# A change to a kernel

A Trainium2 kernel in raw Bass. Each change is traced through the code before it is run; then its result is given, and at the end why.

## The inputs

From the reference program:

~~~python
D_MODEL = 1024
BATCH = 1
SEQ = 512
DEPTH = 1
DEC_BATCH = 8
DEC_SEQ = 4
PAST_LEN = 256
PAGE_SIZE = 128
N_META = 16
EPS = 1e-6
D_FF = 2816
NH_M = 4
DH_M = D_MODEL // NH_M
D_M = NH_M * DH_M
CONV_W = 4
CHUNK_M = 64
NH_D = 8
DH_D = D_MODEL // (2 * NH_D)
DK_D = 2 * DH_D
DV_D = 2 * DH_D
D_D = NH_D * DV_D
ROT_DIM = DH_D // 4
ROPE_THETA = 500000.0
Q_BLOCK = 128
IN_WIDTHS = (D_M, D_M, NH_M, NH_M, NH_D * DK_D, NH_D * DK_D, D_D, D_MODEL, D_MODEL)
N_IN = sum(IN_WIDTHS)
kernel_name = "mlstm_diffattn_gated_hybrid_step"
~~~

The reference program's inputs, by name, type and shape:

~~~text
x_prompt: float32 [1, 512, 1024]
x_sample: float32 [8, 4, 1024]
cache_k: float32 [1, 20, 128, 8, 128]
cache_v: float32 [1, 20, 128, 8, 128]
page_table: int32 [8, 2]
state_C: float32 [1, 8, 4, 256, 256]
state_n: float32 [1, 8, 4, 256]
state_m: float32 [1, 8, 4]
state_conv: float32 [1, 8, 3, 1024]
meta_tokens: float32 [16, 1024]
ffn1_norm: float32 [1, 1024]
ffn1_w_gate: float32 [1, 1024, 2816]
ffn1_w_up: float32 [1, 1024, 2816]
ffn1_w_down: float32 [1, 2816, 1024]
mix_norm: float32 [1, 1024]
w_in: float32 [1, 1024, 7176]
conv_w: float32 [1, 4, 1024]
conv_b: float32 [1, 1024]
w_mq: float32 [1, 4, 256, 256]
w_mk: float32 [1, 4, 256, 256]
w_mv: float32 [1, 4, 256, 256]
b_igate: float32 [1, 4]
b_fgate: float32 [1, 4]
mlstm_norm: float32 [1, 4, 256]
lambda_q1: float32 [1, 64]
lambda_k1: float32 [1, 64]
lambda_q2: float32 [1, 64]
lambda_k2: float32 [1, 64]
subln: float32 [1, 128]
w_proj_a: float32 [1, 1024, 1024]
w_proj_b: float32 [1, 1024, 1024]
w_out: float32 [1, 1024, 1024]
ffn2_norm: float32 [1, 1024]
ffn2_w_gate: float32 [1, 1024, 2816]
ffn2_w_up: float32 [1, 1024, 2816]
ffn2_w_down: float32 [1, 2816, 1024]
final_norm: float32 [1024]
~~~

## The kernel

This version passes the check below. Parts that the changes do not touch are left out, as marked.

~~~python
from contextlib import ExitStack
import numpy as np
import concourse.bass as bass
from concourse import mybir
D = 1024
SEQ, NMETA, NB, DSEQ = 512, 16, 8, 4
PAST, PAGE = 256, 128
DFF = 2816
HM, DHM = 4, 256
HD, DHD = 8, 64
ROT, THETA = 16, 500000.0
EPS = 1e-6
LAMBDA_INIT = 0.2
NP_ = SEQ + NMETA
NS = NB * DSEQ
T = NP_ + NS
H2 = T // 2
DT = D // 128
FT = DFF // 128
KD = FT // 2
N_POOL = NB * (PAST // PAGE) * 5 // 4
OFF_XM, OFF_OM, OFF_GATE = 0, D, 2 * D
OFF_QKV = 2 * D + 2 * HM
OFF_GA = OFF_QKV + 3 * D
# ... lines 25 to 37 stand in the diff
C_M0 = C_SA + 16
C_M1 = C_M0 + 1
C_EPS = C_M1 + 1
# ... lines 41 to 46 left out
C_N = C_LNE + 1
# ... lines 48 to 53 left out
def constants():
# ... lines 55 to 64 left out
    pos = np.concatenate([np.arange(NP_), np.tile(PAST + np.arange(DSEQ), NB)]).astype(np.float32)
    freq = (np.float32(THETA) ** (-np.arange(half, dtype=np.float32) / np.float32(half))).astype(np.float32)
    ang = pos[None, :] * freq[:, None]
    c[:, C_COS:C_COS + T] = 1.0
    for base in (0, 64):
        for o in (0, half):
# ... lines 71 to 77 stand in the diff
    r = np.arange(128)
    w = np.full((128, 60), NEG)
    for k in range(DSEQ):
        w[:, 28 + k] = np.where(k <= r % DSEQ, 0.0, NEG)
    c[:, C_WM:C_WM + 60] = w
    own = r[r % 32 < 8]
    c[own, C_SA + (own // 32) * DSEQ + own % DSEQ] = 1.0
# ... lines 85 to 95 left out
def build(nc, ins, outs, const_ap):
# ... lines 97 to 103 left out
    with ctx:
        cursor = [16512]
        def at(name, shape, dt, offset=None):
            size = int(np.prod(shape[1:])) * 4
            if offset is None:
                offset = cursor[0]
                cursor[0] += (size + 31) // 32 * 32
            return nc.alloc_sbuf_tensor_at(name, shape, dt, offset=offset)
        X = at("X", [128, DT, T], f32)
        xn0 = cursor[0]
        xn_hi = at("xn_hi", [128, DT, T], f32r)
        xn_lo = at("xn_lo", [128, DT, T], f32r)
        slots = cursor[0]
# ... lines 117 to 120 left out
        con = at("con", [128, C_N], f32)
        ones = at("ones", [128, 128], f32)
# ... lines 123 to 125 left out
        rstd = at("rstd", [128, T], f32)
        small = at("small", [128, 64], f32)
        R = cursor[0]
# ... lines 129 to 140 left out
        RQ = R + EXT * DT * 4 + TB4
        E = at("E", [128, DT, EXT], f32, R)
        cc = at("cc", [128, DT, T], f32, R + EXT * DT * 4)
        qm = at("qm", [128, DT, T], f32, RQ)
        km = at("km", [128, DT, T], f32, RQ + TB4)
        RV = RQ + 2 * TB4
        vtok = at("vtok", [128, 6, D], f32, RV)
        RW = RV + 6 * D * 4
        rows = at("rows", [HM, 5, T], f32, RW)
        ktok = at("ktok", [128, 6, D], f32, R)
        P6 = [at(f"P6{i}", [128, 1392], f32, o) for i, o in enumerate((R + 6 * D * 4, slots + 3 * KD * 128 * 4))]
        tC = at("tC", [128, 2, T], f32, R + 6 * D * 4 + 5568)
        small2 = at("small2", [128, 448], f32, RW + 5 * T * 4)
        page_sb = at("page_sb", [1, 16], i32, RW + 5 * T * 4 + 1792)
        rn = at("rn", [128, T], f32, RW + 5 * T * 4 + 1792 + 64)
        REND = 229344
        acc = at("acc", [128, T], f32, RW + 2048)
        sq = at("sq", [128, T], f32, RW + 2048 + T * 4)
        rh = at("rh", [128, T], f32, RW + 2048 + 2 * T * 4)
        junk = at("junk", [112, 5, D], f32, R + FT * T * 4)
        dg = at("dg", [112, 5, 112], f32, RW + 2048 + 2 * T * 4)
        assert R + 2 * FT * T * 4 <= RW + 2048
        gw = at("gw", [128, DT, 36], f32, RQ)
        gw_hi = at("gw_hi", [128, DT, 36], f32r, RQ + 1152)
        gw_lo = at("gw_lo", [128, DT, 36], f32r, RQ + 2304)
        sconv = at("sconv", [24, D], f32, RQ + 4096)
        cvt = at("cvt", [128, DT, 27], f32, slots + 24576)
# ... lines 168 to 173 stand in the diff
        assert slots + 32768 + 1024 <= slots_end
        kwb = at("kwb", [128, 2, DHM], f32, R + 6 * D * 4)
        qs2 = at("qs2", [128, DT, 2, NS], f32, R + 6 * D * 4 + 2048)
        nst = at("nst", [NB, HM, DHM], f32, R + 6 * D * 4 + 4096)
        assert R + 6 * D * 4 + 8192 <= RQ
        cpo = rstd[:, 0:2 * DHM].rearrange("p (a k) -> p a k", a=2)
        iqs = tA[:, 0:256]
        npo = tA[:, 256:512]
        hm_hi = at("hm_hi", [128, DT, T], f32r, R)
        hm_lo = at("hm_lo", [128, DT, T], f32r, R + TB4)
        M = at("M", [128, DT, T], f32, RQ + TB4)
        fac4 = at("fac4", [128, HM, T], f32, RQ + TB4)
        nsq = at("nsq", [128, T], f32, slots + 5 * KD * 128 * 4)
        tM = at("tM", [128, T], f32, R + 6 * D * 4 + 8192)
        assert R + 6 * D * 4 + 8192 + T * 4 <= RQ
        ofac = at("ofac", [128, HD, T], f32, RV)
        assert HD * T <= 6 * D
        qkv = at("qkv", [128, 3 * DT, T], f32, R)
        assert R + 3 * TB4 <= RQ + TB4
        Pat = [at(f"Pat{i}", [128, 2, NP_], f32, R + 2 * TB4 + 2 * NP_ * 4 * i) for i in range(4)]
        q4 = at("q4", [128, HD, 32], f32, R + 2 * TB4 + 8 * NP_ * 4)
        assert 8 * NP_ * 4 + HD * 32 * 4 <= TB4
# ... lines 196 to 216 left out
        ps = ctx.enter_context(nc.psum_tensor("ps", [128, 8, 512], f32))
# ... lines 218 to 238 left out
        nqs = tB[:, 0:256].rearrange("p (i s) -> p i s", i=DT)
        inter = tB[:, 256:512].rearrange("p (i s) -> p i s", i=DT)
        ident = con[:, C_ID:C_ID + 128]
        def sem(name):
            return ctx.enter_context(nc.semaphore(name))
# ... lines 244 to 249 left out
        evac = [sem(f"evac{s}") for s in range(2)]
        tile_hi, tile_lo, om_prod = sem("tile_hi"), sem("tile_lo"), sem("om_prod")
# ... lines 252 to 264 left out
        def two_tiles(name, n, w, off, c0=0):
# ... lines 266 to 269 left out
        p_om = two_tiles("om", DT // 2, win, OFF_OM, NMETA)
# ... lines 271 to 273 left out
        p_a = Phase("pa", DT, DT, (win, ins["w_proj_a"][0]), 128, (OFF_GA, 0), c0=NMETA)
# ... lines 275 to 293 left out
        def split_hi(act, p, j, s):
            act.wait_ge(loaded[s], (j + p.before) * 16)
            act.wait_ge(mm_done[s], j + p.before)
            act.activation(w_hi[s][:, 0:p.nk, :], raw[s][:, 0:p.nk, :], ACT.Copy).then_inc(hi_done[s], 1)
        def split_lo(v, p, j, s):
            v.wait_ge(hi_done[s], j + p.before)
            v.tensor_tensor(w_lo[s][:, 0:p.nk, :], raw[s][:, 0:p.nk, :],
                            w_hi[s][:, 0:p.nk, :].bitcast(f32), ALU.subtract).then_inc(lo_done[s], 1)
        def first_product(pe, p, r, s, ks):
            pe.wait_ge(evac[s], p.ev0)
# ... lines 304 to 313 left out
        def product(pe, p, j, s, bank, x_hi, x_lo, k0=0, first=True, last=True, tiles=None, tile_at=None):
            pe.wait_ge(lo_done[s], j + (p.before + 1))
            for half in range(2):
                cols = slice(p.c0 + half * p.half, p.c0 + (half + 1) * p.half)
                for k in range(p.nk):
                    if tiles is not None and half == 0:
                        pe.wait_ge(tiles, k + 1 if tile_at is None else tile_at(k0 + k))
                    for a, (w, x) in enumerate(((w_hi, x_hi), (w_hi, x_lo), (w_lo, x_hi))):
                        mm = pe.matmul(ps[:, bank + half, 0:p.half], w[s][:, k, :], x[:, k0 + k, cols],
                                       start=first and k == 0 and a == 0,
                                       stop=last and k == p.nk - 1 and a == 2)
            mm.then_inc(mm_done[s], 1)
        def two(bank, p=up1):
# ... lines 327 to 337 left out
        def begin(eng, name):
            for s in (pe_stage, act_stage, dve_stage):
                eng.wait_ge(s, STAGES.index(name))
# ... lines 341 to 361 left out
        def ring_bank(n):
            return 2 * (n % 4)
# ... lines 364 to 395 left out
        stored = sem("stored")
        st_state = [sem(f"st_state{i}") for i in range(3)]
# ... lines 398 to 404 stand in the diff
        ss_ready, r0_ready, dg_ready = sem("ss_ready"), sem("r0_ready"), sem("dg_ready")
        lam_full, sx_full = sem("lam_full"), sem("sx_full")
# ... lines 407 to 420 left out
        iqs_ready, ib_full, ip_ready = sem("iqs_ready"), sem("ib_full"), sem("ip_ready")
        fill_full, fill_done = sem("fill_full"), sem("fill_done")
        bM_full, bM_ready, bm_full, bm_ready = sem("bM_full"), sem("bM_ready"), sem("bm_full"), sem("bm_ready")
        wt_ready, we_ready, om_gated = sem("wt_ready"), sem("we_ready"), sem("om_gated")
        sc_full, p_ready, num_full, sqh_ready = sem("sc_full"), sem("p_ready"), sem("num_full"), sem("sqh_ready")
        ssh_full, u_ready, ln_ready, fac_ready, hm_ready = (sem("ssh_full"), sem("u_ready"), sem("ln_ready"),
                                                            sem("fac_ready"), sem("hm_ready"))
# ... lines 428 to 435 left out
        osb_ready, ob_full, ob_ready = sem("osb_ready"), sem("ob_full"), sem("ob_ready")
        osq_ready, ofac_ready, on_ready, ohi_ready = sem("osq_ready"), sem("ofac_ready"), sem("on_ready"), sem("ohi_ready")
# ... lines 438 to 443 stand in the diff
                ITEMS.append((h, i))
                if h % 4 == 0 and i == 1:
# ... lines 446 to 458 left out
        def _(sp):
            xp = ins["x_prompt"][0]
            sp.dma_start(con[:, 0:128], const_ap[:, 0:128]).then_inc(in_id, 16)
# ... lines 462 to 474 left out
            sp.dma_start(con[:, 128:C_N], const_ap[:, 128:C_N]).then_inc(in_c, 16)
# ... lines 476 to 500 left out
            def load_state(n):
                h, b = pairs[n]
                quad = n // 4
                if quad >= 3:
                    sp.wait_ge(st_state[quad % 3], 64 * (quad // 3))
# ... lines 506 to 536 left out
            for n in range(len(pairs)):
                h, b = pairs[n]
                sp.wait_ge(c_new, n + 1)
                sp.dma_start(C_sample[0, b, h].rearrange("(v p) k -> p v k", p=128),
                             Cb[:, n % 12, :, :]).then_inc(st_state[n // 4 % 3], 16)
# ... lines 542 to 553 left out
            for i, quads in enumerate((3, 3, 2)):
                sp.wait_ge(st_state[i], 64 * quads)
# ... lines 556 to 607 left out
        def _(pe):
# ... lines 609 to 620 left out
            def first(p, r):
# ... lines 622 to 624 left out
            def up(p):
                def body(j, _q, _jn):
                    pe.wait_ge(evac[0], j + p.ev0)
                    product(pe, p, j, 0, 0, xn_hi, xn_lo)
                    pe.wait_ge(evac[1], j + p.ev0)
                    product(pe, p, j, 1, 2, xn_hi, xn_lo)
                loop(pe, p, body, first=1)
            def down_tile(p, u, j, e, tiles=None):
                at_ = None if tiles is None else lambda k: u.lo0 + k + 1
                pe.wait_ge(evac[e], j + p.ev0)
# ... lines 635 to 663 left out
            def pair(p, xs_, first=0):
                def body(j, _q, _jn):
                    for s in range(2):
                        pe.wait_ge(evac[s], j + p.ev0)
                        product(pe, p, j, s, 2 * s, *xs_[s])
                loop(pe, p, body, first=first)
            xn = (xn_hi, xn_lo)
# ... lines 671 to 679 left out
            transpose(ps[:, ring_bank(0), 0:G_N], vecs[:, :], G_N).then_inc(ring_full, 1)
# ... lines 681 to 715 left out
            pe.matmul(ps[:, 6, 0:1], ones[0:1, :], lam2[:, 2:3], start=True, stop=True).then_inc(lam_full, 1)
            pe.wait_ge(glo, 1)
            pe.wait_ge(rn_ready, 2)
            for half in range(2):
                cols = slice(half * H2, (half + 1) * H2)
                for k in range(DT):
                    for a, (w, x) in enumerate(((gw_hi, xn_hi), (gw_hi, xn_lo), (gw_lo, xn_hi))):
# ... lines 723 to 725 left out
            end(pe, pe_stage)
            begin(pe, "project")
# ... lines 728 to 740 stand in the diff
                ring_free(pe, pj("cv", 0))
                pe.wait_ge(cv_ready, 2)
                transpose8(pj("cv", 0), lambda i: cvt[:, i, :], 27)
            def gate_cols():
# ... lines 745 to 747 left out
                for blk, (t0, nt) in enumerate(BLOCKS):
                    for w, r in enumerate((1, 0)):
                        if blk == 5:
                            for c in range(4):
# ... lines 752 to 757 stand in the diff
                    mm = pe.matmul(ps[:, ring_bank(n) + 1, 32 * h:32 * h + 32],
                                   con[0:HM, C_SEL + 128 * h:C_SEL + 128 * h + 128], wrow, start=True, stop=True)
# ... lines 760 to 849 left out
            def back_q(n):
                pe.wait_ge(iqs_ready, n + 1)
                pe.wait_ge(fill_done, min(n + 1, 4))
                if n >= 1:
                    pe.wait_ge(ip_ready, n)
# ... lines 855 to 857 left out
            def fill(n):
                kind = FILLS[n]
                if n >= 1:
                    pe.wait_ge(ip_ready, n)
# ... lines 862 to 865 left out
                elif kind == "nf":
                    for blk in range(5):
                        nt = BLOCKS[blk][1]
                        for j in range(HM):
                            mm = pe.matmul(ps[32 * j:32 * j + 32, 7, 0:DHM], ones[0:nt, 0:32],
                                           ktok[0:nt, blk, DHM * j:DHM * j + DHM], start=blk == 0, stop=blk == 4,
                                           skip_group_check=True)
# ... lines 873 to 895 left out
                final_c(7, part)
            back_q(7)
# ... lines 898 to 904 stand in the diff
                    mm.then_inc(sc_full, 1)
# ... lines 906 to 915 stand in the diff
                for o in range(2):
                    for half in range(2):
                        mm = pe.matmul(ps[:, bank + half, 0:H2], ones[:, :], tC[:, o, half * H2:(half + 1) * H2],
                                       start=o == 0, stop=o == 1, skip_group_check=True)
                mm.then_inc(ssh_full, 1)
            def values(h):
# ... lines 922 to 943 stand in the diff
                                pe.wait_ge(den_ready, h)
                            else:
                                pe.wait_ge(c_fin, 8)
# ... lines 947 to 963 stand in the diff
                                      start=blk == 0, stop=True, skip_group_check=True)
                        q0 = max(t0, SPLIT)
# ... lines 966 to 971 stand in the diff
                values(h)
            pe.wait_ge(bm_ready, HM)
            pe.wait_ge(evac[0], p_om.ev0)
            product(pe, p_om, 0, 0, 0, xn_hi, xn_lo)
            pe.wait_ge(hm_ready, 2 * HM)
            squares_sum(HM - 1, 4)
            end(pe, pe_stage)
            pe.wait_ge(evac[1], p_om.ev0)
# ... lines 980 to 987 stand in the diff
            pair(p_kv, (xn, xn))
            end(pe, pe_stage)
            begin(pe, "rotary")
            n = first_job["rotary"]
            for kind, i in ROTARY:
# ... lines 993 to 1000 left out
                else:
                    t0, nt = BLOCKS[i]
# ... lines 1003 to 1008 left out
            def scores(g):
# ... lines 1010 to 1026 left out
                for m in range(2):
                    mm = pe.matmul(ps[:, b + m, q0:nk], ident_r[:, :], neg_r[:, :], start=False, stop=True,
                                   skip_group_check=True)
# ... lines 1030 to 1046 left out
            def output(g):
# ... lines 1048 to 1054 left out
                nq = 128
                if i == 3:
                    nq = 144
# ... lines 1058 to 1171 left out
        def _(act):
# ... lines 1173 to 1193 left out
            def gated(p, func, to_hi):
                act.activation(small[0:1, 60:61], con[0:1, 0:1], func)
                def body(j, q, jn):
# ... lines 1197 to 1200 left out
                    if to_hi is not None:
                        act.wait_ge(evac[1], j + (p.ev0 + 1))
# ... lines 1203 to 1255 left out
            def hi(i):
                x_done(act, i)
                copy(xn_hi[:, i, :], X[:, i, :], scale=gcol[:, G_FFN1 + i:G_FFN1 + i + 1]).then_inc(xhi_ready, 1)
# ... lines 1259 to 1285 left out
            act.activation(r0[:, 0:5], r0[:, 0:5], ACT.Ln, bias=con[0:112, C_EPS:C_EPS + 1], scale=1.0 / D).then_inc(rn_log, 1)
            act.wait_ge(rn_log, 1)
            act.activation(r0[:, 0:5], r0[:, 0:5], ACT.Exp, scale=-0.5).then_inc(r0_ready, 1)
# ... lines 1289 to 1294 left out
            act.activation(lam2[:, 0:2], lam2[:, 0:2], ACT.Exp).then_inc(lam_exp, 1)
# ... lines 1296 to 1310 left out
            begin(act, "project")
            act.wait_ge(row_arg, 1)
            act.activation(rows[:, 2, :], rows[:, 2, :], ACT.Exp).then_inc(row_fun, 1)
            act.wait_ge(row_fun, 1)
# ... lines 1315 to 1321 stand in the diff
                copy(tok((qm if kind == "q" else km)[:, i, :]), two(b), 1.0 if kind == "q" else DHM ** -0.5).then_inc(ring_act, 1)
            for blk in range(3):
                value_out(blk)
            act.wait_ge(row_arg, 2)
            act.activation(rows[:, 0, :], rows[:, 0, :], ACT.Exp).then_inc(row_fun, 1)
            act.activation(wrow, wrow, ACT.Exp).then_inc(row_fun, 1)
# ... lines 1328 to 1336 left out
            def c_out(n):
# ... lines 1338 to 1340 left out
                copy(cpo[:, n % 2, :], ps[:, 6, DHM:2 * DHM]).then_inc(c_fin, 1)
            act.wait_ge(stored, 64)
            for n in range(8):
# ... lines 1344 to 1353 left out
                copy(iqs, ps[:, 6, 0:DHM]).then_inc(iqs_ready, 1)
                if n < 2:
# ... lines 1356 to 1358 left out
                    else:
                        copy(npo, ps[:, 7, 0:DHM]).then_inc(fill_done, 1)
# ... lines 1361 to 1363 left out
            end(act, act_stage)
            def weights(h):
# ... lines 1366 to 1373 stand in the diff
                act.wait_ge(ln_ready, 1 if h0 == 0 else 2)
                act.activation(fac4[:, h0:h1, :], fac4[:, h0:h1, :], ACT.Exp, scale=-0.5).then_inc(fac_ready, 1)
# ... lines 1376 to 1379 left out
            for h in range(HM):
                act.wait_ge(bm_full, h + 1)
                act.activation(tok(rstd[:, :]), two(0), ACT.Exp, bias=con[:, C_LNE:C_LNE + 1], scale=2.0).then_inc(bm_ready, 1)
                if h + 1 < HM:
                    act.wait_ge(bM_full, h + 2)
                    copy(tok(tA[:, :]), two(0)).then_inc(bM_ready, 1)
                    weights(h + 1)
                else:
                    split_hi(act, p_om, 0, 0)
                    factors(0, h)
                act.wait_ge(num_full, h + 1)
# ... lines 1391 to 1402 stand in the diff
            begin(act, "om")
            def om_body(j, q, jn):
                for s in range(2):
                    prepare(q, jn, s)
                    act.wait_ge(om_in, j * 2 + (s + 1))
                    act.activation(t2[s][:, NMETA:], t2[s][:, NMETA:], ACT.Sigmoid).then_inc(evac[s], 1)
                    act.wait_ge(om_prod, j * 2 + (s + 1))
                    copy(dyn(hm_hi, j * 2 + s, p_om), tok(t2[s], p_om)).then_inc(ohi_ready, 1)
# ... lines 1411 to 1414 left out
            act.wait_ge(mm_done[1], p_a.before + p_a.n)
# ... lines 1416 to 1419 left out
            copy(ident_r[:, :], ident).then_inc(mask_ready, 1)
            copy(neg_r[:, :], con[:, C_NEG:C_NEG + 128]).then_inc(mask_ready, 1)
# ... lines 1422 to 1478 left out
            for half in range(2):
# ... lines 1480 to 1483 left out
                for h in range(4 * half, 4 * half + 4):
                    bank = ring_wait(act, first_job["subln"] + h)
# ... lines 1486 to 1490 left out
            for h in range(HD):
                ring_done(act, first_job["subln"] + h)
                act.activation(ofac[:, h, :], ofac[:, h, :], ACT.Exp, scale=-0.5).then_inc(ofac_ready, 1)
# ... lines 1494 to 1501 left out
            for j in range(DT // 2):
                for s in range(2):
# ... lines 1504 to 1507 left out
                    act.wait_ge(evac[s], j + p_wo.ev0 + 1)
# ... lines 1509 to 1528 left out
        def _(v):
            steps = [0]
            def link(ins_):
                steps[0] += 1
                ins_.then_inc(dve_step, 1)
                v.wait_ge(dve_step, steps[0])
# ... lines 1535 to 1565 left out
            def down(p, r, each):
                def add(j, e):
                    i = 2 * j + e
                    v.wait_ge(mm_done[1], i + p.before + 1)
                    v.tensor_tensor(tok(t2[e], p), two(2 * e, p), tok(rh, p), ALU.mult).then_inc(evac[e], 1)
                    v.wait_ge(evac[e], j + p.ev0 + 1)
                    v.tensor_tensor(X[:, i, p.c0:], X[:, i, p.c0:], t2[e][:, p.c0:], ALU.add).then_inc(x_ready, 1)
# ... lines 1573 to 1585 left out
            for s in range(2):
                v.drain().then_inc(lo_done[s], 1)
                v.drain().then_inc(evac[s], 1)
            v.drain().then_inc(tile_lo, 1)
            v.memset(ones[:, :], 1.0).then_inc(ones_ready, 1)
# ... lines 1591 to 1597 left out
            def lo(i):
                x_done(v, i)
                v.wait_ge(xhi_ready, i + 1)
                v.scalar_tensor_tensor(xn_lo[:, i, :], X[:, i, :], gcol[:, G_FFN1 + i:G_FFN1 + i + 1],
                                       xn_hi[:, i, :].bitcast(f32), ALU.mult, ALU.subtract).then_inc(xlo_done, 1)
# ... lines 1603 to 1636 left out
            es = E[:, :, 3 + NP_:EXT].rearrange("p i (b s) -> p i b s", s=7)
# ... lines 1638 to 1647 left out
            for j in range(p_xm.n):
                for s in range(2):
# ... lines 1650 to 1653 left out
                    v.tensor_tensor(es[:, i, :, 3:7], ps[:, 2 * s + 1, NP_ - H2:H2].rearrange("p (b t) -> p b t", t=DSEQ),
                                    rn[:, NP_:T].rearrange("p (b t) -> p b t", t=DSEQ), ALU.mult).then_inc(evac[s], 1)
                    if j + 1 < p_xm.n:
                        split_lo(v, p_xm, j + 1, s)
                    v.wait_ge(evac[s], j + p_xm.ev0 + 1)
# ... lines 1659 to 1662 left out
                for i in (2 * j, 2 * j + 1):
                    conv(i, cc[:, i, NP_:T].rearrange("p (b t) -> p b t", t=DSEQ),
                         lambda k: es[:, i, :, k:k + DSEQ]).then_inc(conv_ready, 1)
# ... lines 1666 to 1677 left out
            def sam(x):
                return x[:, NP_:T].rearrange("p (b t) -> p b t", t=DSEQ)
            v.wait_ge(gates_read, 2)
            v.tensor_scalar(r[4], r[4], bgate[:, 0:1], None, ALU.add)
            link(v.tensor_scalar(r[0], r[0], bgate[:, 1:2], None, ALU.add))
# ... lines 1683 to 1688 stand in the diff
            v.tensor_copy(cvt[:, :, 0:3], E[:, :, NP_:NP_ + 3])
            v.tensor_copy(cvt[:, :, 3:27].rearrange("p i (b j) -> p i b j", j=3), es[:, :, :, 4:7]).then_inc(cv_ready, 1)
            link(v.memset(r[3], 1.0))
            v.memset(sam(r[3])[:, :, 0:1], 0.0)
            v.wait_ge(row_fun, 2)
            link(v.tensor_tensor(r[1], r[1], r[2], ALU.subtract))
# ... lines 1695 to 1703 left out
            v.tensor_copy(mout[:, 1:9], sam(r[3])[:, :, DSEQ - 1]).then_inc(m_ready, 1)
            v.tensor_scalar(r[2], r[4], -1.0, None, ALU.mult)
            v.tensor_tensor(wrow.rearrange("p (b t) -> p b t", t=DSEQ),
                            m0row.unsqueeze(2).to_broadcast([HM, NB, DSEQ]), sam(r[4]), ALU.subtract)
            v.tensor_scalar(r[0][:, 0:NP_], r[1][:, 0:NP_], r[4][:, NP_ - 1:NP_], None, ALU.subtract)
            v.tensor_tensor(sam(r[0]), sam(r[1]), sam(r[4])[:, :, DSEQ - 1:DSEQ].to_broadcast([HM, NB, DSEQ]),
                            ALU.subtract).then_inc(row_arg, 1)
            v.wait_ge(m_ready, 1)
            v.tensor_scalar(r[3], r[3], -1.0, None, ALU.mult)
# ... lines 1713 to 1719 stand in the diff
            ring_done(v, pj("g", 0))
            for blk, (t0, nt) in enumerate(BLOCKS):
                bank = ring_wait(v, pj("kt", blk))
                if blk == 4:
                    link(v.memset(ktok[:, 4, :], 0.0))
# ... lines 1725 to 1738 left out
            for k in range(2):
                v.tensor_tensor(qs2[:, :, k, :].rearrange("p (h k) s -> p h k s", k=2),
                                qm[:, :, NP_:T].rearrange("p (h k) s -> p h k s", k=2),
                                wbc.unsqueeze(2).to_broadcast([128, HM, 2, NS]), ALU.mult).then_inc(qs_ready, 1)
            def pick_q(n):
                h, r = n // 2, n % 2
                v.wait_ge(ib_full, n + 1)
                v.tensor_copy(inter[:, 2 * h:2 * h + 2, 16 * r:16 * r + 16].rearrange("p o (j t) -> p o j t", t=DSEQ),
                              ps[:, 7, 0:256].rearrange("p (o j c) -> p o j c", o=2, j=4)[:, :, :, 0:DSEQ]
                              ).then_inc(ip_ready, 1)
            ns_ = nst[:, :, :].rearrange("p h d -> p (h d)")
            for n in range(8):
                if n >= 1:
                    pick_q(n - 1)
                for m in range(4 * n, 4 * n + 4):
# ... lines 1754 to 1756 left out
                    v.scalar_tensor_tensor(st, st, wbc[:, h, DSEQ * b + DSEQ - 1:DSEQ * b + DSEQ], ps[:, 2 + m % 4, :],
                                           ALU.mult, ALU.add).then_inc(c_new, 1)
                if n + 2 < 8:
                    masked_k(n + 2)
                if n == 1:
                    v.wait_ge(in_sc, 48)
                    link(v.tensor_tensor(nst[:, :, :], nst[:, :, :], dec8.unsqueeze(2).to_broadcast([NB, HM, DHM]),
                                         ALU.mult))
# ... lines 1765 to 1774 stand in the diff
                    v.tensor_tensor(c, c, ps[0:NB, 7, :], ALU.add).then_inc(fill_done, 1)
# ... lines 1776 to 1800 stand in the diff
            def mean_square(h, bank):
                v.wait_ge(ssh_full, h + 1)
                v.scalar_tensor_tensor(tok(fac4[:, h, :]), two(bank), 1.0 / DHM, tok(rstd[:, :]),
                                       ALU.mult, ALU.add).then_inc(u_ready, 1)
            v.wait_ge(iq_full, 8)
            v.wait_ge(stored, 16 * 5)
            weight_arg(0)
            pick_q(7)
# ... lines 1809 to 1816 stand in the diff
                    mean_square(h - 1, 0)
                if h + 1 < HM:
                    if h == 0:
                        v.wait_ge(st_state[2], 128)
                    weight_arg(h + 1)
# ... lines 1822 to 1829 stand in the diff
            def om_body(j, q, jn):
                for s in range(2):
                    v.wait_ge(mm_done[s], j + (p_om.before + 1))
                    v.wait_ge(ohi_ready, j * 2 + s)
                    o = tok(t2[s], p_om)
                    v.tensor_tensor(o, two(2 * s, p_om), tok(rn, p_om), ALU.mult).then_inc(om_in, 1)
                    prepare(q, jn, s)
                    v.wait_ge(evac[s], j + (p_om.ev0 + 1))
# ... lines 1838 to 1840 left out
                    v.tensor_tensor(o, o, dyn(fac4, j, p_om), ALU.mult).then_inc(om_prod, 1)
                    v.wait_ge(ohi_ready, j * 2 + (s + 1))
                    v.tensor_tensor(dyn(hm_lo, j * 2 + s, p_om), o, dyn(hm_hi, j * 2 + s, p_om).bitcast(f32),
                                    ALU.subtract).then_inc(tile_lo, 1)
# ... lines 1845 to 1847 left out
            def a_body(j, q, jn):
                v.wait_ge(mm_done[0], j + (p_a.before + 1))
                v.wait_ge(evac[1], j + p_a.ev0)
                v.tensor_tensor(tok(tA, p_a), two(0, p_a), tok(rn, p_a), ALU.mult).then_inc(g_in, 1)
                prepare(q, jn, 0)
                v.wait_ge(evac[0], j + (p_a.ev0 + 1))
                v.wait_ge(mm_done[1], j + (p_a.before + 1))
                v.tensor_tensor(dyn(M, j, p_a), two(2, p_a), tok(tA, p_a), ALU.mult).then_inc(evac[1], 1)
                prepare(q, jn, 1)
            loop(v, p_a, a_body)
            v.wait_ge(mm_done[1], p_a.before + p_a.n)
            v.memset(qkv[:, 0:DT, 0:NMETA], 0.0)
            def q_body(j, q, jn):
                for s in range(2):
                    v.wait_ge(mm_done[s], j + (p_q.before + 1))
                    v.scalar_tensor_tensor(dyn(qkv, j * 2 + s, p_q), two(2 * s, p_q), DHD ** -0.5, tok(rn, p_q),
                                           ALU.mult, ALU.mult).then_inc(evac[s], 1)
                    prepare(q, jn, s)
            loop(v, p_q, q_body)
            def kv_body(j, q, jn):
                for s in range(2):
                    v.wait_ge(mm_done[s], j + (p_kv.before + 1))
                    v.tensor_tensor(dyn(qkv, j * 2 + (DT + s)), two(2 * s), tok(rn), ALU.mult).then_inc(evac[s], 1)
# ... lines 1871 to 1876 left out
            for n, (kind, i) in enumerate(ROTARY, first_job["rotary"]):
                if kind == "rope":
                    bank = ring_wait(v, n)
                    v.tensor_tensor(tok(t2[i % 2][:, :]), two(bank), tok(sin), ALU.mult).then_inc(ring_dve, 1)
                    link(v.tensor_tensor(qkv[:, i, :], qkv[:, i, :], cos, ALU.mult))
                    v.tensor_tensor(qkv[:, i, :], qkv[:, i, :], t2[i % 2][:, :], ALU.add).then_inc(rot_ready, 1)
            end(v, dve_stage)
            begin(v, "attend")
            def combine(g):
# ... lines 1886 to 1897 left out
                v.scalar_tensor_tensor(p[:, 0, 0:nk], p[:, 0, 0:nk], rinv[:, c:c + 1], p[:, 1, 0:nk],
                                       ALU.mult, ALU.add).then_inc(a_ready, 1)
# ... lines 1900 to 2060 left out
~~~

## The check

Each version is built for the chip and then run in the instruction-level simulator with its race detector on. The run must end, and the outputs must be finite and agree with the reference within bounds. A version can fail by a data race, a semaphore race, a deadlock, NaN or inf, wrong values, a read of memory that it has not written, or a refusal by the build. The simulator fills memory that was never written with NaN and refuses most reads of bytes that still belong to an earlier tile.

## Change 1, to the kernel above

~~~diff
--- before.py
+++ after.py
@@ -25,13 +25,14 @@
 OFF_GB = OFF_GA + D
 SPLIT = 256
 BLOCKS = [(0, 128), (128, 128), (256, 128), (384, 128), (512, 16), (NP_, NS)]
-WOFF = [0, 528, 928, 1200, 1344, 1360]
+WOFF = [0, 528, 928, 1200, 1344, 1392]
+TAIL = T - 512
 EXT = 3 + NP_ + NB * 7
 NEG = -1.0e30
 G_FFN1, G_MIX, G_FFN2, G_FINAL, G_CW, G_CB, G_ML, G_SUB, G_N = 0, 8, 16, 24, 32, 64, 72, 80, 81
 C_ID, C_CAUSAL, C_NEG, C_ROT = 0, 128, 256, 384
 C_BLK = 512
-C_BM = C_BLK + NS
+C_BM = C_BLK + TAIL
 C_SEL = C_BM + NB
 C_WM = C_SEL + HM * 128
 C_SA = C_WM + 60
@@ -71,7 +72,8 @@
             c[base + o:base + o + half, C_COS:C_COS + T] = np.cos(ang)
             c[base + o:base + o + half, C_SIN:C_SIN + T] = np.sin(ang)
     s = np.arange(NS)
-    c[0:NS, C_BLK:C_BLK + NS] = (s[:, None] // DSEQ == s[None, :] // DSEQ) & (s[:, None] <= s[None, :])
+    c[0:16, C_BLK:C_BLK + 16] = i[0:16, None] <= i[None, 0:16]
+    c[16:TAIL, C_BLK + 16:C_BLK + TAIL] = (s[:, None] // DSEQ == s[None, :] // DSEQ) & (s[:, None] <= s[None, :])
     c[0:NS, C_BM:C_BM + NB] = s[:, None] // DSEQ == np.arange(NB)[None, :]
     for h in range(HM):
         c[h, C_SEL + 128 * h:C_SEL + 128 * (h + 1)] = 1.0
@@ -168,6 +170,7 @@
         cvo = at("cvo", [27, D], f32, slots + 24576 + 1024)
         xs4 = at("xs4", [128, DT, 4, NS], f32, slots + 24576 + 1024 + 4096)
         assert slots + 24576 + 1024 + 4096 + DT * 4 * NS * 4 <= slots_end
+        xv = rstd[:, 0:DT * TAIL].rearrange("p (i s) -> p i s", i=DT)
         Cb = at("Cb", [128, 12, 2, DHM], f32, slots)
         CT = at("CT", [128, 4, 2, DHM], f32, slots + 24576)
         nrow = at("nrow", [NS, DHM], f32, slots + 32768)
@@ -398,7 +401,7 @@
         st_n = sem("st_n")
         st_k = [sem(f"st_k{i}") for i in range(2)]
         st_c = [sem(f"st_c{i}") for i in range(2)]
-        den_ready = sem("den_ready")
+        den_ready, inter_in = sem("den_ready"), sem("inter_in")
         ones_ready, lam_row, lam_exp, lam_neg = sem("ones_ready"), sem("lam_row"), sem("lam_exp"), sem("lam_neg")
         x_ready, sq_ready, acc_done = sem("x_ready"), sem("sq_ready"), sem("acc_done")
         xt_full, x_act, x_dve = sem("xt_full"), sem("x_act"), sem("x_dve")
@@ -438,6 +441,9 @@
         t2 = [tA, tB]
         FILLS = ("nT", "nf", "nn0", "nn1")
         C_PARTS = ((0,), (1,), (2,), (3, 4))
+        HBLOCKS = BLOCKS[0:4] + [(512, TAIL)]
+        def queries(blk):
+            return NP_ - HBLOCKS[blk][0] if blk < 4 else TAIL
         ITEMS = []
         for h in range(HD):
             for i in range(4):
@@ -728,13 +734,14 @@
             def values(blk):
                 n, (t0, nt) = pj("v", blk), BLOCKS[blk]
                 ring_free(pe, n)
-                if blk == 5:
+                if blk >= 4:
                     pe.wait_ge(cv_ready, 1)
                 for h in range(HM):
                     for k in range(2):
                         i = 2 * h + k
-                        x = E[:, i, 3 + t0:3 + t0 + nt] if blk < 5 else xs4[:, i, :, :].rearrange("p c s -> p (c s)")
-                        mm = pe.matmul(ps[0:nt if blk < 5 else 128, ring_bank(n) + h // 2, DHM * (h % 2):DHM * (h % 2) + DHM],
+                        x = (E[:, i, 3 + t0:3 + t0 + nt] if blk < 4 else xv[:, i, :] if blk == 4 else
+                             xs4[:, i, :, :].rearrange("p c s -> p (c s)"))
+                        mm = pe.matmul(ps[0:(128, 128, 128, 128, TAIL, 128)[blk], ring_bank(n) + h // 2, DHM * (h % 2):DHM * (h % 2) + DHM],
                                        x, mlw[:, 0, i, :], start=k == 0, stop=k == 1)
                 mm.then_inc(ring_full, 1)
             def conv_out():
@@ -752,6 +759,7 @@
                                 pe.matmul(ps[32 * c:32 * c + 32, ring_bank(n), 40 + 4 * w:44 + 4 * w], rows[:, r, NP_:T],
                                           con[0:HM, C_ID:C_ID + HM], start=True, stop=True)
                             continue
+                        nt = TAIL if blk == 4 else nt
                         transpose(ps[0:nt, ring_bank(n), 8 * blk + 4 * w:8 * blk + 4 * w + 4], rows[:, r, t0:t0 + nt], HM)
                 transpose(ps[0:NB, ring_bank(n), 64:68], wlast, HM)
                 for h in range(HM):
@@ -898,7 +906,7 @@
             end(pe, pe_stage)
             def scores(h):
                 def score(out, blk, q0, nq):
-                    t0, nt = BLOCKS[blk]
+                    t0, nt = HBLOCKS[blk]
                     for k in range(2):
                         mm = pe.matmul(out, km[:, 2 * h + k, t0:t0 + nt], qm[:, 2 * h + k, q0:q0 + nq],
                                        start=k == 0, stop=k == 1)
@@ -906,10 +914,9 @@
                 pe.wait_ge(bM_ready, h + 1)
                 score(ps[:, 0, 0:SPLIT], 0, 0, SPLIT)
                 score(ps[:, 1, 0:NP_ - SPLIT], 0, SPLIT, NP_ - SPLIT)
-                for blk in range(1, 6):
-                    t0, nt = BLOCKS[blk]
-                    nq = NP_ - t0 if blk < 5 else NS
-                    pe.wait_ge(p_ready, 7 * h + blk)
+                for blk in range(1, 5):
+                    (t0, nt), nq = HBLOCKS[blk], queries(blk)
+                    pe.wait_ge(p_ready, 6 * h + blk)
                     score(ps[0:nt, (blk + 1) % 2, 0:nq], blk, t0, nq)
             def squares_sum(h, bank):
                 pe.wait_ge(sqh_ready, h + 1)
@@ -922,22 +929,20 @@
                 P = P6[h % 2]
                 if h >= 1:
                     pe.wait_ge(hm_ready, 2 * h)
-                for blk, (t0, nt) in enumerate(BLOCKS):
-                    pe.wait_ge(p_ready, 7 * h + blk + 2)
+                for blk, (t0, nt) in enumerate(HBLOCKS):
+                    pe.wait_ge(p_ready, 6 * h + blk + 2)
                     if blk == 1 and h >= 1:
-                        pe.wait_ge(p_ready, 7 * h + 7)
+                        pe.wait_ge(p_ready, 6 * h + 6)
                         squares_sum(h - 1, 0)
                     if blk == 2:
                         if h >= 1:
                             pe.wait_ge(u_ready, h)
                         else:
-                            pe.wait_ge(p_ready, 7)
+                            pe.wait_ge(p_ready, 6)
                         spread(h, 3).then_inc(bm_full, 1)
                     if blk == 3 and h + 1 < HM:
                         pe.wait_ge(bm_ready, h + 1)
                         spread(h + 1, 2).then_inc(bM_full, 1)
-                    if blk == 5 and h == 0:
-                        pe.wait_ge(ip_ready, 8)
                     for o in range(3):
                         if blk == 0 and o == 2:
                             if h >= 1:
@@ -947,17 +952,9 @@
                                 pe.wait_ge(ip_ready, 8)
                         w = vtok[0:nt, blk, DHM * h + 128 * o:DHM * h + 128 * o + 128] if o < 2 else ones[0:nt, :]
                         b = 2 + 2 * o
-                        if blk == 5:
-                            out = ps[:, b + 1, NP_ - SPLIT:T - SPLIT]
-                            pe.matmul(out, w, P[0:nt, WOFF[5]:WOFF[5] + NS], start=False, stop=True,
-                                      skip_group_check=True)
-                            if o < 2:
-                                mm = pe.matmul(out, ident, inter[:, 2 * h + o, :], start=False, stop=True,
-                                               skip_group_check=True)
-                            else:
-                                for k in range(2):
-                                    mm = pe.matmul(out, ones[:, :], nqs[:, 2 * h + k, :], start=False, stop=k == 1,
-                                                   skip_group_check=True)
+                        if blk == 4:
+                            mm = pe.matmul(ps[:, b + 1, 512 - SPLIT:T - SPLIT], w, P[0:nt, WOFF[4]:WOFF[5]],
+                                           start=False, stop=True, skip_group_check=True)
                             continue
                         if t0 < SPLIT:
                             pe.matmul(ps[:, b, t0:SPLIT], w, P[0:nt, WOFF[blk]:WOFF[blk] + SPLIT - t0],
@@ -966,6 +963,8 @@
                         pe.matmul(ps[:, b + 1, q0 - SPLIT:NP_ - SPLIT], w,
                                   P[0:nt, WOFF[blk] + q0 - t0:WOFF[blk] + NP_ - t0],
                                   start=blk == 0, stop=True, skip_group_check=True)
+                mm = pe.matmul(ps[:, 7, NP_ - SPLIT:T - SPLIT], ones[:, :], nqs[:, 2 * h, :],
+                               start=False, stop=True, skip_group_check=True)
                 mm.then_inc(num_full, 1)
             for h in range(HM):
                 scores(h)
@@ -980,8 +979,11 @@
             product(pe, p_om, 0, 1, 2, xn_hi, xn_lo)
             pair(p_om, (xn, xn), first=1)
             end(pe, pe_stage)
-            begin(pe, "a_qkv")
-            pair(p_a, (xn, (hm_hi, hm_lo)))
+            pe.wait_ge(evac[0], p_a.ev0)
+            product(pe, p_a, 0, 0, 0, xn_hi, xn_lo)
+            pe.wait_ge(evac[1], p_a.ev0)
+            product(pe, p_a, 0, 1, 2, hm_hi, hm_lo, tiles=tile_lo, tile_at=lambda k: p_om.lo0 + k + 1)
+            pair(p_a, (xn, (hm_hi, hm_lo)), first=1)
             for s in range(2):
                 pe.wait_ge(evac[s], p_a.ev0 + p_a.n)
             pair(p_q, (xn, xn))
@@ -1315,7 +1317,7 @@
             act.activation(rows[:, 2, :], rows[:, 2, :], ACT.Ln, bias=1.0).then_inc(row_fun, 1)
             def value_out(blk):
                 b = ring_wait(act, pj("v", blk))
-                nt = BLOCKS[blk][1] if blk < 5 else 128
+                nt = (128, 128, 128, 128, TAIL, 128)[blk]
                 copy(vtok[0:nt, blk, :], wide(b, nt, D)).then_inc(ring_act, 1)
             def query_key_out(kind, i):
                 b = ring_wait(act, pj(kind, i))
@@ -1366,8 +1368,7 @@
                 P = P6[h % 2]
                 act.wait_ge(wt_ready, h + 1)
                 act.activation(P[:, 0:WOFF[4]], P[:, 0:WOFF[4]], ACT.Exp)
-                act.activation(P[0:16, WOFF[4]:WOFF[5]], P[0:16, WOFF[4]:WOFF[5]], ACT.Exp)
-                act.activation(P[0:NS, WOFF[5]:], P[0:NS, WOFF[5]:], ACT.Exp).then_inc(we_ready, 1)
+                act.activation(P[0:TAIL, WOFF[4]:], P[0:TAIL, WOFF[4]:], ACT.Exp).then_inc(we_ready, 1)
             def factors(h0, h1):
                 act.wait_ge(u_ready, h1)
                 act.activation(fac4[:, h0:h1, :], fac4[:, h0:h1, :], ACT.Ln).then_inc(ln_ready, 1)
@@ -1391,12 +1392,12 @@
                 for o in range(2):
                     copy(qm[:, 2 * h + o, 0:SPLIT], ps[:, 2 + 2 * o, 0:SPLIT])
                     copy(qm[:, 2 * h + o, SPLIT:T], ps[:, 3 + 2 * o, 0:T - SPLIT]).then_inc(hm_ready, 1)
+                if h == HM - 1:
+                    split_hi(act, p_om, 0, 1)
                 for half, (c0, c1) in enumerate(((0, SPLIT), (SPLIT, T))):
                     c = act.activation(nsq[:, c0:c1], ps[:, 6 + half, 0:c1 - c0], ACT.Square, scale=EPS ** 0.5)
                 c.then_inc(den_ready, 1)
-                if h == HM - 1:
-                    split_hi(act, p_om, 0, 1)
-                act.wait_ge(hm_ready, 2 * h + 2)
+                act.wait_ge(inter_in, h + 1)
                 act.activation(tC[:, :, :], qm[:, 2 * h:2 * h + 2, :], ACT.Square).then_inc(sqh_ready, 1)
             factors(HM - 1, HM)
             end(act, act_stage)
@@ -1683,6 +1684,8 @@
             link(v.tensor_scalar(r[1], r[0], 0.0, None, ALU.min))
             v.scalar_tensor_tensor(r[2], r[1], 2.0, r[0], ALU.mult, ALU.subtract).then_inc(row_arg, 1)
             v.memset(vtok[:, 4, :], 0.0)
+            v.tensor_copy(xv[:, :, 0:16], E[:, :, 3 + 512:3 + NP_])
+            v.tensor_copy(xv[:, :, 16:TAIL].rearrange("p i (b t) -> p i b t", t=DSEQ), es[:, :, :, 3:7])
             for k in range(4):
                 c = v.tensor_copy(xs4[:, :, k, :].rearrange("p i (b t) -> p i b t", t=DSEQ), es[:, :, :, 3:7])
             c.then_inc(cv_ready, 1)
@@ -1713,7 +1716,7 @@
             bank = ring_wait(v, pj("g", 0))
             a32 = small2[:, 0:48]
             v.tensor_copy(a32[:, 0:32], ps[:, bank, 0:32])
-            v.tensor_copy(a32[0:16, 32:40], ps[0:16, bank, 32:40])
+            v.tensor_copy(a32[0:TAIL, 32:40], ps[0:TAIL, bank, 32:40])
             v.tensor_copy(a32[:, 40:48], ps[:, bank, 40:48])
             v.tensor_copy(dec8, ps[0:NB, bank, 64:68])
             v.tensor_copy(small2[:, 80:208], ps[:, bank + 1, 0:128]).then_inc(ring_dve, 1)
@@ -1765,10 +1768,13 @@
                     v.wait_ge(fill_done, 1)
                     v.wait_ge(qs_ready, 2)
                     for h in range(HM):
-                        v.tensor_tensor(nqs[:, 2 * h:2 * h + 2, :].rearrange("p k (b t) -> p k b t", t=DSEQ),
+                        c = v.tensor_tensor(nqs[:, 2 * h:2 * h + 2, :].rearrange("p k (b t) -> p k b t", t=DSEQ),
                                         qs2[:, 2 * h:2 * h + 2, 0, :].rearrange("p k (b t) -> p k b t", t=DSEQ),
                                         nT.rearrange("p k (b h) -> p k b h", h=HM)[:, :, :, h:h + 1]
                                         .to_broadcast([128, 2, NB, DSEQ]), ALU.mult)
+                    link(c)
+                    np_ = nqs.rearrange("p (h k) s -> p h k s", k=2)
+                    v.tensor_tensor(np_[:, :, 0, :], np_[:, :, 0, :], np_[:, :, 1, :], ALU.add)
                 if n in (2, 3):
                     v.wait_ge(fill_full, n + 1)
                     c = ns_[:, 512 * (n - 2):512 * (n - 2) + 512]
@@ -1776,25 +1782,28 @@
             def weight_arg(h):
                 v.wait_ge(bM_ready, h + 1)
                 P, m = P6[h % 2], tA if h else tM
-                for blk, (t0, nt) in enumerate(BLOCKS):
-                    nq_ = NP_ - t0 if blk < 5 else NS
-                    c = v.tensor_scalar(P[0:nt, WOFF[blk]:WOFF[blk] + nq_], m[0:nt, t0:t0 + nq_],
+                for blk, (t0, nt) in enumerate(HBLOCKS):
+                    c = v.tensor_scalar(P[0:nt, WOFF[blk]:WOFF[blk + 1]], m[0:nt, t0:t0 + queries(blk)],
                                         acol[0:nt, blk, 0, h:h + 1], 0.0, ALU.add, ALU.min)
                 c.then_inc(wt_ready, 1)
             def masks(h):
                 v.wait_ge(we_ready, h + 1)
-                for blk, (t0, nt) in enumerate(BLOCKS):
-                    mask = con[0:nt, C_CAUSAL:C_CAUSAL + nt] if blk < 5 else con[0:NS, C_BLK:C_BLK + NS]
+                for blk, (t0, nt) in enumerate(HBLOCKS):
+                    mask = con[0:nt, C_CAUSAL:C_CAUSAL + nt] if blk < 4 else con[0:nt, C_BLK:C_BLK + nt]
                     d = P6[h % 2][0:nt, WOFF[blk]:WOFF[blk] + nt]
                     c = v.tensor_tensor(d, d, mask, ALU.mult)
                 link(c)
             def weighted(h, n):
                 blk = max(n - 1, 0)
-                t0, nt = BLOCKS[blk]
-                c0, nq_ = ((0, SPLIT), (SPLIT, NP_ - SPLIT))[n] if n < 2 else (0, NP_ - t0 if blk < 5 else NS)
+                t0, nt = HBLOCKS[blk]
+                c0, nq_ = ((0, SPLIT), (SPLIT, NP_ - SPLIT))[n] if n < 2 else (0, queries(blk))
                 p = P6[h % 2][0:nt, WOFF[blk] + c0:WOFF[blk] + c0 + nq_]
-                v.wait_ge(sc_full, 7 * h + n + 1)
+                v.wait_ge(sc_full, 6 * h + n + 1)
                 v.tensor_tensor(p, ps[0:nt, n % 2, 0:nq_], p, ALU.mult).then_inc(p_ready, 1)
+            def add_inter(h):
+                v.wait_ge(hm_ready, 2 * h + 2)
+                q = qm[:, 2 * h:2 * h + 2, NP_:T]
+                v.tensor_tensor(q, q, inter[:, 2 * h:2 * h + 2, :], ALU.add).then_inc(inter_in, 1)
             def denominator(h):
                 v.wait_ge(den_ready, h + 1)
                 link(v.tensor_tensor(rstd[:, :], rstd[:, :], nsq[:, :], ALU.max))
@@ -1809,8 +1818,10 @@
             end(v, dve_stage)
             masks(0)
             for h in range(HM):
-                for n in range(7):
+                for n in range(6):
                     weighted(h, n)
+                    if h >= 1 and n == 1:
+                        add_inter(h - 1)
                     if h >= 1 and n == 3:
                         denominator(h - 1)
                 if h >= 1:
@@ -1822,8 +1833,9 @@
                     masks(h + 1)
                 else:
                     split_lo(v, p_om, 0, 0)
+            add_inter(HM - 1)
+            split_lo(v, p_om, 0, 1)
             denominator(HM - 1)
-            split_lo(v, p_om, 0, 1)
             mean_square(HM - 1, 4)
             end(v, dve_stage)
             begin(v, "om")
~~~

### Trace

1. The hunks in order:
- Constants: `WOFF[5]` 1360→1392, `TAIL` = 48, `C_BLK` 32→48 columns wide, holding a 16×16 causal block and the 32×32 sample block.
- `xv`, a view of `rstd`; semaphore `inter_in`; `HBLOCKS` and `queries`.
- PE projection: `values(4)` uses 48 tokens of `xv`. The gate transposes for block 4 have 48 columns.
- PE heads: six scores instead of seven. Block 4 covers 512..559. The `ident`/`inter` matmuls go, and one `nqs` matmul goes into bank 7.
- PE `a_qkv`: `begin` goes, and the first pair is written out with `tile_lo` waits.
- ACT: `value_out`, `weights`, `split_hi(act, p_om, 0, 1)` moved before the `nsq` squares, and an `inter_in` wait.
- DVE: copies into `xv`, 48 rows of `a32`, the `nqs` pair sum, `weight_arg`/`masks`/`weighted` over `HBLOCKS`, `add_inter`, and `split_lo(v, p_om, 0, 1)` moved before `denominator(HM - 1)`.

2. Constants. The widths of P are 528, 400, 272, 144 and 48, so the offsets 0, 528, 928, 1200, 1344 and 1392 match, and `P6` is 1392 wide. `C_BM` and later names move by 16 columns, and `con` grows 64 bytes. The hidden allocations prevent a full sum. The array `i` in the mask line is defined in omitted lines.

3. `xv`: 8·48 = 384 columns of 560. Its writers are two `tensor_copy` on DVE, ahead of the `xs4` copies whose last carries `cv_ready` 1. PE now waits `cv_ready` 1 for `blk >= 4`. `cpo`, on the same bytes, is written by ACT in a later stage, after ACT itself has taken `ring_wait` for value block 4. `vtok[0:48, 4, :]` now has nonzero rows 16..47. `ktok[:, 4, :]` is zeroed by memset before its rows are filled, so a product over all rows would add zero there. This closes for the printed lines.

4. Gate columns: the transposes write `ps[0:48, bank, 32:40]` and DVE reads the same 48 rows. `acol[0:48, 4, 0, h]` then has data for tokens 512..559. Pairs across the prompt/sample border are clamped to ≤ 0, exponentiated and multiplied by mask 0.

5. Score counts. Per head there are two scores for block 0, then blocks 1..4, total 6. Block 1 in head 0 waits `p_ready` 1 and uses bank 0, freed by n = 0. Block 4 waits 4 and uses bank 1, freed by n = 3. In head 3, block 4 waits 18+4 = 22, with the same pairing. `values` waits 6h+2 up to 6h+6, and `weighted` increments exactly 6 times. No count disagrees.

6. Accumulation. Block 0 uses `start=True` in bank b+1 on columns 0:272. Block 4 writes columns 256:304 with `start=False`. The Trainium skill's PSUM page says a start clears the bits of the whole bank, and a later matmul without it adds where the bit is set and overwrites where clear. Columns 256:272 therefore add and 272:304 overwrite. The `nqs` matmul then adds onto bank 7 columns 272:304. Summing the two k halves first gives the same denominator, and `link(c)` orders the sum after the products. The `num_full` increment rides on this last matmul.

7. `add_inter`: does the square read `qm` before the addition? DVE waits `hm_ready` 2h+2, adds `inter` and increments `inter_in`. ACT waits `inter_in` h+1 before squaring. For h = 0, DVE performs it at head 1, n = 1, needing only scores 0 and 1 of that head. ACT's `hm_ready` needs `num_full`. No cycle appears. The last one comes after the loop, with `hm_ready` 8.

8. PE `p_a`: slot 0 reads `xn`, and slot 1 waits `tile_lo` per k. `evac` and `lo_done` waits remain. DVE increments `tile_lo` after writing `hm_lo` from `hm_hi`, which `ohi_ready` orders. The removed `begin` is covered for these operands.

9. The moved splits. In the last head ACT now issues:
`split_hi(act, p_om, 0, 1)` (increments `hi_done[1]`), then two squares into `nsq`, then `den_ready`.
DVE issues `add_inter(3)` (waits `hm_ready` 8), `split_lo(v, p_om, 0, 1)` (waits `hi_done[1]`, writes `w_lo[1][:, 0:8, :]`), then `denominator(3)`, which waits `den_ready` 4 and reads `nsq`. Do `w_lo[1]` and `nsq` share bytes? `nsq` is placed at `slots + 5 * KD * 128 * 4`, so at slots+28160, through 2240 bytes. One weight buffer is 11·128·4 = 5632 bytes, so six buffers are 33792 bytes, and `nsq` begins where the sixth begins.

10. Which buffer is sixth? The declarations are omitted, but the old order decides between the candidates, given six contiguous buffers. `raw[1]` is read by the old split after the last squares, so `nsq` there would destroy it. `w_hi[1]` was written by ACT with no wait for `denominator(3)` to read `nsq`. `raw[0]`, `w_hi[0]` and `w_lo[0]` belong to the slot 0 split, whose results PE needs after the last squares; the squares would overwrite them or race with their use. Only `w_lo[1]` fits: formerly its write followed `denominator(HM - 1)` on the same queue. It also fits `P6[1]` at the fourth buffer, where `w_hi[1]` is written only after `num_full` 4.

11. Now the overlap by time. The split writes 8·128·4 = 4096 bytes from slots+28160, covering all 2240 bytes of `nsq`. The last wait before it is `hi_done[1]`, incremented before the `nsq` squares. ACT waits for nothing from DVE between its split and the squares; `inter_in` comes after them. DVE's split does not wait for `den_ready`. So ACT's write of `nsq` and DVE's write of `w_lo[1]` are unordered on every schedule. If the split lands second, `denominator(3)` reads weight residue; if first, the first weight tile of `p_om` slot 1 is corrupted.

12. Weighing: counts, bank reuse and masks hold. The certain fault is the unordered pair of writes in step 11, which the race detector should meet before any comparison of values. Wrong values would be only its consequence. The remaining uncertainty is the hidden buffer layout. A data race is forecast.

Verdict before the run: it fails with a data race (chance of passing: 6 in 100).

### Result

The version failed with a data race.

~~~text
RaceCondition: Single-core race (core 0)
WRITE(w_lo1_57) without proper synchronization with prior op WRITE(nsq_111) which is Activation instruction #291, but this WRITE is only synchronized with Activation instructions through #290.
Prior Instruction I-8510 : ACT Activation out=[dt.float32@nsq_111_set:[[560, 128], [1, 256]]] in=[dt.float32@ps_set+3072:[[4096, 128], [1, 256]], 0, 0.001, 0] func=ActivationFunctionType.Square 
[cut]
~~~

## Trying a fix

Step 11 found this fault: `nsq_111` is written by Activation #291, the first square, and `w_lo1_57` by the early `split_lo(v, p_om, 0, 1)`, synchronized only through #290, likely `split_hi`. The DVE split must follow `denominator(HM - 1)`, which waits `den_ready` and reads `nsq`.

~~~diff
--- before.py
+++ after.py
@@ -1835,6 +1835,6 @@
                     split_lo(v, p_om, 0, 0)
             add_inter(HM - 1)
+            denominator(HM - 1)
             split_lo(v, p_om, 0, 1)
-            denominator(HM - 1)
             mean_square(HM - 1, 4)
             end(v, dve_stage)
~~~

`denominator(3)` waits `den_ready` 4 after both squares and reads `nsq` before DVE overwrites those bytes, the order of the passing version. No count or address changes. ACT's earlier `split_hi` needs nothing from this DVE split, so no cycle appears. The remaining risk is a fault hidden behind the stopped run, chiefly the removed `begin` before `p_a`, whose printed `evac`, `lo_done` and `tile_lo` waits seem sufficient. A pass is likely. Chance of passing: 86 in 100.

The patched version passed the check.

The run confirms the patch for the simulator's check; the patched version was not run on a chip. It cures the fault: the DVE split again follows the linked read of `nsq`. It gives up one line of the change, so this split no longer runs ahead of the wait on `den_ready`; ACT's earlier `split_hi` stays. Placing `nsq` off the weight buffers could have kept the move, given bytes free at that time. The part of `split_hi` in the message was marked as likely.

## Why change 1 failed

The rule that decides the case comes from the message and the code: a write over bytes that another engine writes must be ordered against that engine's access by semaphore waits, on one side or the other. Before the change, `denominator(HM - 1)` stood ahead of this split on DVE: it waited on `den_ready`, which ACT's squares increment, and linked its read of `nsq` before the weight tile took the bytes.

A chip can be harmed too. The Trainium skill's architecture page says that engines run in parallel and that unsynced access to the same memory is a real hazard; either `nsq` or the weight tile can be lost (not run).

The trace in hindsight. The forecast before the first run was right, and by the real cause. Steps 9 to 11 decided it. Recounted: 11·128·4 = 5632, five of these make 28160, 560·4 = 2240, and 6·3 + 4 = 22; all hold. Steps 9 and 10 rested on left-out declarations, assuming six contiguous buffers and inferring the sixth from the old order; the tensor names in the message confirm that `w_lo[1]` and `nsq` share bytes. Step 3 limits itself to printed lines, but it rests partly on left-out readers of `vtok`, and its order of `cpo` after value block 4 rests on left-out calls and stage lines of ACT. The patched version supports the closings on counts, masks, accumulation, `add_inter` and the removed `begin` in the simulator, since it keeps those lines.

To carry over. When an instruction is moved ahead of a wait on its own queue, list the tensors placed by hand over the bytes that it reads or writes, and check that the remaining waits, on either engine, still order it against every conflicting access to them.
